# A change to a kernel

A Trainium2 kernel in raw Bass. Each change is traced through the code before it is run; then its result is given, and at the end why.

## The inputs

From the reference program:

~~~python
D_MODEL = 1024
BATCH = 1
SEQ = 512
DEPTH = 1
MLA_HEADS = 8
MLA_NOPE_DIM = 64
MLA_ROPE_DIM = 32
MLA_V_DIM = 64
MLA_Q_RANK = 256
MLA_KV_RANK = 128
MOBA_HEADS = 8
MOBA_HEAD_DIM = 64
MOBA_BLOCK = 256
MOBA_TOPK = 3
MOBA_Q_CHUNK = 32
D_FF = 4 * D_MODEL
ROPE_THETA = 10000.0
NORM_EPS = 1e-6
Q_BLOCK = 128
NEG_INF = -1e30
MLA_WIDTH = MLA_HEADS * MLA_V_DIM
MOBA_WIDTH = MOBA_HEADS * MOBA_HEAD_DIM
MIX_WIDTH = MLA_WIDTH + MOBA_WIDTH
IN_COLS = MLA_Q_RANK + MLA_KV_RANK + MLA_ROPE_DIM + 3 * MOBA_WIDTH
kernel_name = 'hymba_mla_moba_sandwich_layer'
_drawn_inputs = setup_inputs
def setup_inputs(seed: int = 0) -> dict:
    key = jax.random.key(seed)
    ks = jax.random.split(key, 14)
    def nrm(k, shape, scale):
        return jax.random.normal(k, shape, jnp.float32) * scale
    def gain(k, n):
        return 1.0 + 0.05 * jax.random.normal(k, (DEPTH, n), jnp.float32)
    return {
        'x': nrm(ks[0], (BATCH, SEQ, D_MODEL), 1.0),
        'attn_pre_g': gain(ks[1], D_MODEL),
        'w_in': nrm(ks[2], (DEPTH, D_MODEL, IN_COLS), D_MODEL ** -0.5),
        'mla_q_norm_g': gain(ks[3], MLA_Q_RANK),
        'w_mla_q_up': nrm(ks[4], (DEPTH, MLA_Q_RANK, MLA_HEADS * (MLA_NOPE_DIM + MLA_ROPE_DIM)), MLA_Q_RANK ** -0.5),
        'mla_kv_norm_g': gain(ks[5], MLA_KV_RANK),
        'w_mla_kv_up': nrm(ks[6], (DEPTH, MLA_KV_RANK, MLA_HEADS * (MLA_NOPE_DIM + MLA_V_DIM)), MLA_KV_RANK ** -0.5),
        'w_out': nrm(ks[7], (DEPTH, MIX_WIDTH, D_MODEL), MIX_WIDTH ** -0.5),
        'attn_post_g': gain(ks[8], D_MODEL),
        'mlp_pre_g': gain(ks[9], D_MODEL),
        'w_up': nrm(ks[10], (DEPTH, D_MODEL, D_FF), D_MODEL ** -0.5),
        'w_down': nrm(ks[11], (DEPTH, D_FF, D_MODEL), D_FF ** -0.5),
        'mlp_post_g': gain(ks[12], D_MODEL),
    }
def setup_inputs(seed=0):
    import zlib
    import numpy as np
    out = dict(_drawn_inputs(seed))
    spreads = {}
    factors = {}
    for name, (base, spread) in spreads.items():
        noise = np.random.default_rng([zlib.crc32(name.encode()), seed]).standard_normal(out[name].shape)
        drawn = base * np.exp(spread * noise) if base else spread * noise
        out[name] = __import__('jax').numpy.asarray(drawn.astype(out[name].dtype))
    for name, factor in factors.items():
        out[name] = (out[name] * factor).astype(out[name].dtype)
    return out
~~~

## The kernel

This version passes the check below. Parts that the changes do not touch are left out, as marked.

~~~python
from contextlib import ExitStack
import concourse.bass as bass
from concourse import mybir
F32 = mybir.dt.float32
F32R = mybir.dt.float32r
BF16 = mybir.dt.bfloat16
ALU = mybir.AluOpType
ACT = mybir.ActivationFunctionType
AX_X = mybir.AxisListType.X
P = 128
EPS = 1e-6
NEG = -1e30
NOPE, ROPE, VD = 64, 32, 64
HEADS = 8
MOBA_D = 64
TOP = 512
def build(nc, x, attn_pre_g, w_in, mla_q_norm_g, w_mla_q_up, mla_kv_norm_g, w_mla_kv_up, w_out,
          attn_post_g, mlp_pre_g, w_up, w_down, mlp_post_g, rope_table, out):
    S, D = x.shape[1], x.shape[2]
    F = w_up.shape[2]
    QR, KVR = w_mla_q_up.shape[1], w_mla_kv_up.shape[1]
    NT = S // P
    ND = D // P
    NF = F // P
    CA = QR + KVR + ROPE
    HW = HEADS * MOBA_D
    QH = NOPE + ROPE
    CW = 2048
    NH = 2 * HEADS
    SCALE = [float(QH) ** -0.5] * HEADS + [float(MOBA_D) ** -0.5] * HEADS
    assert (S, D, F, NT, CA) == (512, 1024, 4096, 4, 416)
    x_v = x[0].rearrange("(t p) d -> t p d", p=P)
    out_v = out[0].rearrange("(t p) d -> t p d", p=P)
# ... lines 34 to 38 left out
    IN_CH = [0, 1, 2, 3, 4, 5, 8, 9]
    Q_CH, KV_CH = 6, 7
    OUT_CH = [10, 11, 12, 13]
    UP_CH = 14
    DOWN_CH = UP_CH + NF // 2
    NO = len(OUT_CH)
    def w_slot(r):
        return 1 - r % 2 if r > KV_CH else r % 2
    GROUP_COLS = [(0, CA), (CA, HW), (CA + HW, HW), (CA + 2 * HW, HW)]
    TRI = NT * (NT + 1) // 2 * P
    with ExitStack() as ctx:
        def sb(name, shape, dt=F32, stack=ctx):
            return stack.enter_context(nc.sbuf_tensor(name, shape, dt))
        def sem(name):
            return ctx.enter_context(nc.semaphore(name))
        uT_hi = sb("uT_hi", [P, ND, S], F32R)
        uT_lo = sb("uT_lo", [P, ND, S], F32R)
        raw = [sb(f"w_raw{i}", [P, CW]) for i in range(2)]
        w_hi = [sb(f"w_hi{i}", [P, CW], F32R) for i in range(2)]
        w_lo = [sb(f"w_lo{i}", [P, CW], F32R) for i in range(2)]
        g_in = sb("g_in", [P, ND])
        g_up = sb("g_up", [P, ND])
        ident = sb("ident", [P, P])
        ident_b = sb("ident_b", [P, P], BF16)
        mask_b = sb("mask_b", [P, P], BF16)
        half = sb("half", [P, 1])
        stat = sb("stat", [P, 6, NT, 4])
        att = ExitStack()
        with ExitStack() as mla:
            cT_hi = sb("cT_hi", [P, 3, S], F32R, stack=mla)
            cT_lo = sb("cT_lo", [P, 3, S], F32R, stack=mla)
            wkv_hi = sb("wkv_hi", [P, HEADS * P], F32R, stack=mla)
            wkv_lo = sb("wkv_lo", [P, HEADS * P], F32R, stack=mla)
            q_nat = sb("q_nat", [P, NT, HEADS * QH], stack=mla)
        wo_hi = [sb(f"wo_hi{i}", [P, CW], F32R, stack=att) for i in range(2)]
        wo_lo = [sb(f"wo_lo{i}", [P, CW], F32R, stack=att) for i in range(2)]
        mq_nat = sb("mq_nat", [P, NT, HW], stack=att)
        mk_nat = sb("mk_nat", [P, NT, HW], stack=att)
        with ExitStack() as start:
            x_sb = sb("x_sb", [P, NT, D], stack=start)
            junk_pre = sb("junk_pre", [P, D], BF16, stack=start)
        v_hi = sb("v_hi", [P, 2, NT, HW], F32R, stack=att)
        v_lo = sb("v_lo", [P, 2, NT, HW], F32R, stack=att)
        qT_hi = [sb(f"qT_hi{i}", [P, S], F32R, stack=att) for i in range(2)]
        qT_lo = [sb(f"qT_lo{i}", [P, S], F32R, stack=att) for i in range(2)]
        kT_hi = [sb(f"kT_hi{i}", [P, S], F32R, stack=att) for i in range(2)]
        kT_lo = [sb(f"kT_lo{i}", [P, S], F32R, stack=att) for i in range(2)]
        mx = sb("mx", [P, 2, NT], stack=att)
        nb = sb("nb", [P, 2, NT], stack=att)
        rs = sb("rs", [P, 2, NT], stack=att)
        ri = sb("ri", [P, 2, NT], stack=att)
        with ExitStack() as pre:
            lat_g = sb("lat_g", [P, QR + KVR], stack=pre)
            rope_sb = sb("rope_sb", [P, NT, rope_table.shape[1]], stack=pre)
            cn = sb("cn", [P, NT, QR + KVR], stack=pre)
            kr = sb("kr", [P, NT, ROPE], stack=pre)
            krr = sb("krr", [P, NT, ROPE], stack=pre)
            rt1 = sb("rt1", [P, 2, HW], stack=pre)
            rt2 = sb("rt2", [P, 2, HW], stack=pre)
        probs = [sb(f"probs{i}", [P, TRI], stack=att) for i in range(2)]
        pT_hi = [sb(f"pT_hi{i}", [P, TRI], F32R, stack=att) for i in range(2)]
        pT_lo = [sb(f"pT_lo{i}", [P, TRI], F32R, stack=att) for i in range(2)]
        att.close()
        act_sb = sb("act_sb", [P, NF, S])
        h_sb = sb("h_sb", [P, NT, D])
        relu = sb("relu", [P, 2, S])
        a_hi = [sb(f"a_hi{i}", [P, 2, S], F32R) for i in range(2)]
        a_lo = [sb(f"a_lo{i}", [P, 2, S], F32R) for i in range(2)]
        post_g = sb("post_g", [P, D])
        un = sb("un", [P, D])
        junk_post = sb("junk_post", [P, D], BF16)
        ps = [ctx.enter_context(nc.psum_tensor(f"bank{b}", [P, TOP], F32)) for b in range(8)]
# ... lines 111 to 121 left out
        w_used = sem("w_used")
        zeroed, consts = sem("zeroed"), sem("consts")
        sq = sem("sq")
        pool_step = sem("pool_step")
# ... lines 126 to 141 left out
        kT_full, kh, kl = sem("kT_full"), sem("kh"), sem("kl")
        s_full, s_nb, s_exp = sem("s_full"), sem("s_nb"), sem("s_exp")
        s_ri, s_norm = sem("s_ri"), sem("s_norm")
        pT_full, ph, pl = sem("pT_full"), sem("ph"), sem("pl")
# ... lines 146 to 152 left out
        def p_off(t):
            return P * (t * (t + 1) // 2)
        PT_OFF = [0, TOP, 2 * TOP, 2 * TOP - P]
        def slot(i):
            return i % 2 if i < HEADS else (i // 2) % 2
        def before(i):
            return i - 2 if i <= HEADS else i - 3
        def prepared(i):
            return i < NH and (i < HEADS or i % 2 == 0)
        def preps(i):
            return i + 1 if i < HEADS else HEADS + (i - HEADS) // 2 + 1
        def qk_banks(i):
            return [(0, 1), (2, 3), (3, 6)][i] if i < 3 else (3, 7)
        S_AT = [(0, 0), (1, 0), (0, P), (2, 0)]
        S_ORDER = [3, 1, 0, 2]
        PT_AT = [(3, 0), (4, 0), (5, 0), (4, 3 * P)]
        PT_ORDER = [0, 1, 3, 2]
        PT_COPY = [(3, 0, TOP), (4, TOP, TOP), (5, 2 * TOP, 2 * P)]
        PIECE = 512
        OUT_PIECES = {i: [i - 4] if i < HEADS else [2 * i - 12, 2 * i - 11] for i in range(4, 14)}
        block = ctx.enter_context(nc.Block())
        @block.sync
        def _(sp):
            def chunk(r, src, n):
                if r - 2 in OUT_CH:
                    sp.wait_ge(wo_ready, OUT_CH.index(r - 2) + 1)
                elif r >= 2:
                    sp.wait_ge(w_ready, r - 1)
                k = src.shape[1]
                dst = raw[r % 2][:, 0:n].rearrange("p (k n) -> p k n", k=k)
                sp.dma_start(dst, src).then_inc(raw_in[r % 2], 16)
            def in_chunk(i):
                g, part = i // 2, i % 2
                c0, n = GROUP_COLS[g]
                chunk(IN_CH[i], w_in_v[:, 4 * part:4 * part + 4, c0:c0 + n], 4 * n)
            def x_half(t, b):
                w = slice(TOP * b, TOP * b + TOP)
                sp.dma_start(x_sb[:, t, w], x_v[t][:, w]).then_inc(x_in[t][b], 16)
            x_half(0, 0)
# ... lines 192 to 203 left out
            for i in range(2, 6):
                in_chunk(i)
            sp.dma_start(g_up[:, :], mlp_pre_g[0].rearrange("(k p) -> p k", p=P), allow_slow_non_contiguous=True).then_inc(g_up_in, 16)
            chunk(Q_CH, w_q_v, 2 * HEADS * QH)
            chunk(KV_CH, w_mla_kv_up.rearrange("o p n -> p o n"), HEADS * P)
# ... lines 209 to 215 left out
            sp.dma_start(post_g[:, :], attn_post_g.to_broadcast([P, D])).then_inc(g_post_in, 16)
            for j in range(2):
                chunk(UP_CH + j, w_up_v[:, :, 256 * j:256 * j + 256], CW)
            with sp.Fori(1, NF // 4) as i:
                for j in range(2):
                    sp.wait_ge(w_ready, i * 2 + (UP_CH + j - 1 - NO))
                    sp.dma_start(raw[j][:, :].rearrange("p (k n) -> p k n", k=ND),
                                 w_up_v[:, :, bass.ds(i * 512 + j * 256, 256)]).then_inc(raw_in[j], 16)
            with sp.Fori(0, NF // 4) as i:
                for j in range(2):
                    sp.wait_ge(w_ready, i * 2 + (DOWN_CH + j - 1 - NO))
                    sp.dma_start(raw[j][:, :].rearrange("p (k n) -> p k n", k=2),
                                 w_down_v[:, bass.ds(i * 4 + 2 * j, 2), :]).then_inc(raw_in[j], 16)
            sp.wait_ge(y_s, 2 * NT)
            sp.dma_start(post_g[:, :], mlp_post_g.to_broadcast([P, D])).then_inc(g_post_in, 16)
            for n in range(2 * NT):
                t, c = n // 2, TOP * (n % 2)
                sp.wait_ge(h_ready, 2 * NT + n + 1)
                sp.dma_start(out_v[t][:, c:c + TOP], h_sb[:, t, c:c + TOP]).then_inc(out_done, 16)
            sp.wait_ge(out_done, 16 * 2 * NT)
        @block.gpsimd
        def _(pool):
            nc.gpsimd.memset(ident[:, :], 0.0).then_inc(zeroed, 1)
            nc.gpsimd.memset(ident_b[:, :], 0.0).then_inc(zeroed, 1)
            nc.gpsimd.memset(mask_b[:, :], 0.0).then_inc(zeroed, 1)
            nc.gpsimd.memset(half[:, :], -0.5).then_inc(zeroed, 1)
            pool.wait_ge(zeroed, 4)
            for m in (ident, ident_b):
                nc.gpsimd.affine_select(out=m[:, :], in_=m[:, :], compare_op=ALU.not_equal, fill=1.0, base=0,
                                        pattern=[[-1, P]], channel_multiplier=1).then_inc(consts, 1)
            nc.gpsimd.affine_select(out=mask_b[:, :], in_=mask_b[:, :], compare_op=ALU.is_ge, fill=NEG, base=0,
                                    pattern=[[-1, P]], channel_multiplier=1).then_inc(consts, 1)
            own = [0]
            def step(ins):
                own[0] += 1
                ins.then_inc(pool_step, 1)
                pool.wait_ge(pool_step, own[0])
            def rms(norm, t, n, n_sq, parts=1, by=None, squared=False):
                s = stat[:, norm, t, :]
                add = EPS
                if parts == 2:
                    pool.wait_ge(sq, n_sq - 1)
                    step(nc.gpsimd.tensor_scalar(s[:, 2:3], s[:, 0:1], 1.0 / n, EPS, ALU.mult, ALU.add))
                    add = s[:, 2:3]
                pool.wait_ge(sq, n_sq)
                step(nc.gpsimd.tensor_scalar(s[:, 2:3], s[:, parts - 1:parts], 1.0 / n, add, ALU.mult, ALU.add))
                last = nc.gpsimd.tensor_tensor(s[:, 3:4], s[:, 2:3], half[:, :], ALU.pow)
                if by is not None or squared:
                    step(last)
                    last = nc.gpsimd.tensor_tensor(s[:, 3:4], s[:, 3:4], s[:, 3:4] if squared else by, ALU.mult)
                last.then_inc(rstd, 1)
            for t in range(NT):
                rms(0, t, D, t + 1)
            for t in range(NT):
                rms(1, t, QR, NT + 2 * t + 1, by=stat[:, 0, t, 3:4])
                rms(2, t, KVR, NT + 2 * t + 2, by=stat[:, 0, t, 3:4])
            for n in range(2 * NT):
                t = n % NT
                pool.wait_ge(rope_m, n + 1)
                nc.gpsimd.tensor_tensor((mq_nat, mk_nat)[n // NT][:, t, :], rt1[:, n % 2, :], rt2[:, n % 2, :],
                                        ALU.add).then_inc(roped, 1)
            def out_piece(n):
                per = CW // PIECE
                c, w = n // per, slice(PIECE * (n % per), PIECE * (n % per) + PIECE)
                s = w_slot(OUT_CH[c])
                hi, lo = (w_hi[s], w_lo[s]) if c < 2 else (wo_hi[c - 2], wo_lo[c - 2])
                pool.wait_ge(wo_hi_ready, n + 1)
                last = nc.gpsimd.tensor_tensor(lo[:, w], raw[c % 2][:, w], hi[:, w].bitcast(F32), ALU.subtract)
                if n % per == per - 1:
                    last.then_inc(wo_ready, 1)
            for i in range(NH):
                for n in OUT_PIECES.get(i - 1, []):
                    out_piece(n)
                for n, t in enumerate(S_ORDER):
                    pool.wait_ge(s_ri, 2 * i + (1 if n == 0 else 2))
                    pr = probs[i % 2][:, p_off(t):p_off(t) + P * (t + 1)]
                    nc.gpsimd.tensor_tensor(pr, pr, ri[:, i % 2, t:t + 1].to_broadcast([P, P * (t + 1)]),
                                            ALU.mult).then_inc(s_norm, 1)
            for t in range(NT):
                rms(3, t, D, 3 * NT + 2 * t + 2, parts=2)
            for t in range(NT):
                rms(4, t, D, 5 * NT + t + 1, squared=True)
            for t in range(NT):
                rms(5, t, D, 6 * NT + 2 * t + 2, parts=2)
        @block.scalar
        def _(act):
            act.dma_start(g_in[:, :], attn_pre_g[0].rearrange("(k p) -> p k", p=P), allow_slow_non_contiguous=True).then_inc(g_in_in, 16)
            SLOT_LEFT = {2: (w_used, 1), 3: (proj, NT), 4: (w_used, 2), 5: (proj, 2 * NT), 6: (w_used, 3),
                         8: (proj, 3 * NT), 9: (qup, 2 * NT), 10: (w_used, 4), 11: (proj, 4 * NT),
                         12: (kT_full, HEADS), 13: (kT_full, HEADS), 14: (w_used, 5), 15: (w_used, 6)}
            def arrived(r):
                act.wait_ge(raw_in[r % 2], 16 * (r // 2 + 1))
                if r in SLOT_LEFT:
                    act.wait_ge(*SLOT_LEFT[r])
            def hi_part(out, whole, scale=1.0):
                return nc.scalar.activation(out, whole, ACT.Copy, scale=scale)
            def in_hi(i):
                r, n = IN_CH[i], GROUP_COLS[i // 2][1]
# ... lines 314 to 325 left out
            squares = [0]
            def square(src, norm, t, col, scale=1.0):
                if squares[0]:
                    act.wait_ge(sq, squares[0])
                squares[0] += 1
                junk = junk_pre if norm <= 2 else junk_post
                nc.scalar.activation(junk[:, 0:src.shape[1]], src, ACT.Square, scale=scale,
                                     accum_out=stat[:, norm, t, col:col + 1]).then_inc(sq, 1)
            def transposed_hi(n0, t):
                for b in range(2):
                    act.wait_ge(uT_full, n0 + 2 * t + b + 1)
                    hi_part(uT_hi[:, 4 * b:4 * b + 4, P * t:P * t + P],
                            ps[2 * t + b][:, :].rearrange("p (k n) -> p k n", k=4)).then_inc(uh, 1)
            def input_hi(t, b):
                act.wait_ge(uT_full, NT * b + t + 1)
                hi_part(uT_hi[:, 4 * b:4 * b + 4, P * t:P * t + P],
                        ps[4 + t][:, :].rearrange("p (k n) -> p k n", k=4)).then_inc(uh, 1)
# ... lines 343 to 371 left out
            for i in range(2):
                hi_part(kT_hi[i][NOPE:QH, :], ps[3][0:ROPE, :]).then_inc(krh, 1)
            in_hi(5)
            arrived(Q_CH)
# ... lines 376 to 382 left out
                               ps[n][:, 0:4 * QH]).then_inc(qup_c, 1)
            for t in range(NT):
                act.wait_ge(v_full, t + 1)
                hi_part(v_hi[:, 0, t, :], ps[t][:, :]).then_inc(vh, 1)
            in_hi(7)
            def q_part(i):
                if prepared(i):
                    act.wait_ge(qT_full, preps(i))
                    if i >= 2:
                        act.wait_ge(s_full, 3 * (before(i) + 1))
                    rows = QH if i < HEADS else P
                    hi_part(qT_hi[slot(i)][0:rows, :], ps[qk_banks(i)[0]][0:rows, :]).then_inc(qh, 1)
            def k_part(i):
                if prepared(i):
                    act.wait_ge(kT_full, preps(i))
                    if i >= 2:
                        act.wait_ge(s_full, 3 * (before(i) + 1))
                    rows = NOPE if i < HEADS else P
                    hi_part(kT_hi[slot(i)][0:rows, :], ps[qk_banks(i)[1]][0:rows, :]).then_inc(kh, 1)
            def exps(i, tiles):
                if i >= 2:
                    act.wait_ge(pT_full, 3 * (i - 1))
                for t in tiles:
                    j = S_ORDER.index(t)
                    act.wait_ge(s_nb, 2 * i + (1 if j == 0 else 2))
                    b, c = S_AT[t]
                    n = P * (t + 1)
                    nc.scalar.activation(probs[i % 2][:, p_off(t):p_off(t) + n], ps[b][:, c:c + n], ACT.Exp,
                                         bias=nb[:, i % 2, t:t + 1], scale=SCALE[i],
                                         accum_out=rs[:, i % 2, t:t + 1]).then_inc(s_exp, 1)
            def p_part(i):
                if i >= 2:
                    act.wait_ge(o_full, i - 1)
                for n, (b, c, w) in enumerate(PT_COPY):
                    act.wait_ge(pT_full, 3 * i + n + 1)
                    hi_part(pT_hi[i % 2][:, c:c + w], ps[b][:, 0:w]).then_inc(ph, 1)
            def o_part(i):
                act.wait_ge(o_full, i + 1)
                r0 = VD * (i % 2)
                hi_part(uT_hi[r0:r0 + VD, i // 2, :], ps[6][0:VD, :]).then_inc(oh, 1)
            def out_piece(n):
                per = CW // PIECE
                c, w = n // per, slice(PIECE * (n % per), PIECE * (n % per) + PIECE)
                if n % per == 0:
                    arrived(OUT_CH[c])
                hi = w_hi[w_slot(OUT_CH[c])] if c < 2 else wo_hi[c - 2]
                hi_part(hi[:, w], raw[OUT_CH[c] % 2][:, w]).then_inc(wo_hi_ready, 1)
            for i in (0, 1):
                q_part(i)
                k_part(i)
            exps(0, S_ORDER)
            for t in range(NT):
                if t == 3:
# ... lines 436 to 442 left out
            for i in range(1, NH + 2):
# ... lines 444 to 459 left out
                if i + 1 < NH:
                    exps(i + 1, S_ORDER[n:])
            def mlp_hi(j, r, gains=True):
                act.wait_ge(raw_in[j], (r - j) * 8 + 16)
                if gains:
                    for k in range(ND):
                        w = slice(256 * k, 256 * k + 256)
                        last = hi_part(w_hi[1 - j][:, w], raw[j][:, w], g_up[:, k:k + 1])
                else:
                    last = hi_part(w_hi[1 - j][:, :], raw[j][:, :])
                last.then_inc(wh_ready, 1)
            act.wait_ge(g_up_in, 16)
            for j in range(2):
                act.wait_ge(*SLOT_LEFT[UP_CH + j])
                mlp_hi(j, UP_CH + j)
            def y_squares(norm, n, t, scale=1.0):
                for b in range(2):
                    act.wait_ge(y_full, 2 * n + b + 1)
                    square(ps[2 * t + b][:, :], norm, t, b, scale)
            for t in range(NT):
                y_squares(3, t, t)
# ... lines 481 to 483 left out
            for t in range(NT):
                square(h_sb[:, t, :], 4, t, 0)
            def up_step(i, first=False, last=False):
                for j in range(2):
                    if not (first and j == 0):
                        act.wait_ge(up_full, i * 4 + 2 * j)
                        mlp_hi(1 - j, i * 2 + (UP_CH + j + 1), not (last and j == 1))
                    for m in range(2):
                        act.wait_ge(up_full, i * 4 + (2 * j + m + 1))
                        if not (first and j == 0):
                            act.wait_ge(a_ready, i * 4 + (2 * j + m - 1))
                        nc.scalar.activation(relu[:, m, :], ps[2 * j + m][:, :], ACT.Relu).then_inc(relu_c, 1)
            up_step(0, first=True)
            act.wait_ge(a_ready, 2)
            hi_part(a_hi[0][:, :, :], act_sb[:, 0:2, :]).then_inc(ah, 1)
# ... lines 499 to 501 left out
            def down_hi(j, c):
                mlp_hi(j, c + DOWN_CH, False)
                hi_part(a_hi[j][:, :, :], act_sb[:, bass.ds(c * 2, 2), :]).then_inc(ah, 1)
# ... lines 505 to 515 left out
        def _(dve):
            own = [0]
            def step(ins):
                own[0] += 1
                ins.then_inc(dve_step, 1)
                dve.wait_ge(dve_step, own[0])
            def lo_part(out, whole, hi):
                return nc.vector.tensor_tensor(out, whole, hi.bitcast(F32), ALU.subtract)
            def lo_scaled(out, whole, scale, hi):
                return nc.vector.scalar_tensor_tensor(out=out, in0=whole, scalar=scale, in1=hi.bitcast(F32),
                                                      op0=ALU.mult, op1=ALU.subtract)
            def in_lo(i):
                r, n = IN_CH[i], GROUP_COLS[i // 2][1]
                dve.wait_ge(*((first_h, 1) if i == 0 else (wh_ready, r + 1)))
                for k in range(4):
                    if i == 0 and k >= 1:
                        last.then_inc(first_ready, 1)
                        dve.wait_ge(*((first_h, k + 1) if k < 3 else (wh_ready, 1)))
                    w, kg = slice(n * k, n * k + n), 4 * (i % 2) + k
                    last = lo_scaled(w_lo[w_slot(r)][:, w], raw[r % 2][:, w], g_in[:, kg:kg + 1], w_hi[w_slot(r)][:, w])
                last.then_inc(w_ready, 1)
            def transposed_lo(n0, t):
                for b in range(2):
                    dve.wait_ge(uh, n0 + 2 * t + b + 1)
                    sl = (slice(None), slice(4 * b, 4 * b + 4), slice(P * t, P * t + P))
                    lo_part(uT_lo[sl], ps[2 * t + b][:, :].rearrange("p (k n) -> p k n", k=4), uT_hi[sl]).then_inc(ul, 1)
            def input_lo(t, b):
                dve.wait_ge(uh, NT * b + t + 1)
                sl = (slice(None), slice(4 * b, 4 * b + 4), slice(P * t, P * t + P))
                lo_part(uT_lo[sl], ps[4 + t][:, :].rearrange("p (k n) -> p k n", k=4), uT_hi[sl]).then_inc(ul, 1)
# ... lines 546 to 558 left out
            for t in range(NT):
                dve.wait_ge(kr_c, t + 1)
                for norm, c0, n in ((1, 0, QR), (2, QR, KVR)):
                    dve.wait_ge(rstd, NT + 2 * t + norm)
                    nc.vector.scalar_tensor_tensor(out=cn[:, t, c0:c0 + n], in0=ps[t][:, c0:c0 + n],
                                                   scalar=stat[:, norm, t, 3:4], in1=lat_g[:, c0:c0 + n],
                                                   op0=ALU.mult, op1=ALU.mult).then_inc(cn_ready, 1)
            dve.wait_ge(tab_in, 16)
            cosM, sinM = rope_sb[:, :, 0:32], rope_sb[:, :, 32:96]
            cosL, sinL = rope_sb[:, :, 96:112], rope_sb[:, :, 112:144]
            def pairs(a, d):
                return a.rearrange("p t (s d) -> p t s d", s=2, d=d)
            k4 = pairs(kr[:, :, :], 16)
            m1 = rt1[:, 0, 0:NT * ROPE].rearrange("p (t s d) -> p t s d", t=NT, s=2)
            m2 = rt2[:, 0, 0:NT * ROPE].rearrange("p (t s d) -> p t s d", t=NT, s=2)
            nc.vector.tensor_tensor(m1, k4, cosL.unsqueeze(2).to_broadcast([P, NT, 2, 16]), ALU.mult)
            nc.vector.tensor_tensor(m2[:, :, 0, :], k4[:, :, 1, :], sinL[:, :, 0:16], ALU.mult)
            step(nc.vector.tensor_tensor(m2[:, :, 1, :], k4[:, :, 0, :], sinL[:, :, 16:32], ALU.mult))
            nc.vector.tensor_tensor(pairs(krr[:, :, :], 16), m1, m2, ALU.add).then_inc(krr_ready, 1)
            dve.wait_ge(krr_ready, 1)
            def rotate(n):
# ... lines 580 to 587 left out
                def product(o, i, table, g):
                    return nc.vector.scalar_tensor_tensor(out=o, in0=i, scalar=r, op0=ALU.mult, op1=ALU.mult,
                                                          in1=table.unsqueeze(1).to_broadcast([P, g, 32]))
                product(o1, ps[4 + t][:, :].rearrange("p (g d) -> p g d", d=32), cosM[:, t, :], 2 * HEADS)
# ... lines 592 to 601 left out
            for i in range(2):
                lo_part(kT_lo[i][NOPE:QH, :], ps[3][0:ROPE, :], kT_hi[i][NOPE:QH, :]).then_inc(krl, 1)
            in_lo(5)
            dve.wait_ge(wh_ready, Q_CH + 1)
# ... lines 606 to 611 left out
            in_lo(6)
            dve.wait_ge(roped, 2 * NT)
            for t in range(NT):
                dve.wait_ge(qup_c, 2 * t + 2)
                q4 = q_nat[:, t, :].rearrange("p (h c) -> p h c", c=QH)[:, :, NOPE:QH].rearrange("p h (s d) -> p h s d", s=2)
                m1 = rt1[:, t % 2, 0:HEADS * ROPE].rearrange("p (h s d) -> p h s d", h=HEADS, s=2)
                m2 = rt2[:, t % 2, 0:HEADS * ROPE].rearrange("p (h s d) -> p h s d", h=HEADS, s=2)
                cs = cosL[:, t, :].unsqueeze(1).unsqueeze(1).to_broadcast([P, HEADS, 2, 16])
                nc.vector.tensor_tensor(m1, q4, cs, ALU.mult)
                for s in range(2):
                    last = nc.vector.tensor_tensor(m2[:, :, s, :], q4[:, :, 1 - s, :],
                                                   sinL[:, t, 16 * s:16 * s + 16].unsqueeze(1).to_broadcast([P, HEADS, 16]),
                                                   ALU.mult)
                step(last)
                nc.vector.tensor_tensor(q4, m1, m2, ALU.add).then_inc(q_roped, 1)
            for t in range(NT):
                dve.wait_ge(vh, t + 1)
                lo_part(v_lo[:, 0, t, :], ps[t][:, :], v_hi[:, 0, t, :]).then_inc(vl, 1)
            in_lo(7)
            def maxes(i, tiles):
                for t in tiles:
                    n = S_ORDER.index(t)
                    b, c = S_AT[t]
                    dve.wait_ge(s_full, 3 * i + min(n + 1, 3))
                    last = nc.vector.reduce_max(mx[:, i % 2, t:t + 1], ps[b][:, c:c + P * (t + 1)], AX_X)
                    if n in (0, 3):
                        step(last)
                        w = slice(t, t + 1) if n == 0 else slice(0, 3)
                        nc.vector.tensor_scalar(nb[:, i % 2, w], mx[:, i % 2, w], -SCALE[i], None,
                                                ALU.mult).then_inc(s_nb, 1)
            def inverse_sums(i):
                for n, w in enumerate((slice(3, 4), slice(0, 3))):
                    dve.wait_ge(s_exp, NT * i + (1, NT)[n])
                    if i >= 2:
                        dve.wait_ge(s_norm, NT * (i - 1))
                    nc.vector.reciprocal(ri[:, i % 2, w], rs[:, i % 2, w]).then_inc(s_ri, 1)
            def q_part(i):
                if prepared(i):
                    dve.wait_ge(qh, preps(i))
                    rows = QH if i < HEADS else P
                    s = slot(i)
                    lo_part(qT_lo[s][0:rows, :], ps[qk_banks(i)[0]][0:rows, :], qT_hi[s][0:rows, :]).then_inc(ql, 1)
            def k_part(i):
                if prepared(i):
                    dve.wait_ge(kh, preps(i))
                    rows = NOPE if i < HEADS else P
                    s = slot(i)
                    lo_part(kT_lo[s][0:rows, :], ps[qk_banks(i)[1]][0:rows, :], kT_hi[s][0:rows, :]).then_inc(kl, 1)
            def p_part(i):
                for n, (b, c, w) in enumerate(PT_COPY):
                    dve.wait_ge(ph, 3 * i + n + 1)
                    lo_part(pT_lo[i % 2][:, c:c + w], ps[b][:, 0:w], pT_hi[i % 2][:, c:c + w]).then_inc(pl, 1)
            def o_part(i):
                dve.wait_ge(oh, i + 1)
                r0 = VD * (i % 2)
                lo_part(uT_lo[r0:r0 + VD, i // 2, :], ps[6][0:VD, :], uT_hi[r0:r0 + VD, i // 2, :]).then_inc(ol, 1)
# ... lines 668 to 682 left out
            for i in range(1, NH + 2):
# ... lines 684 to 695 left out
                if i >= 2:
                    o_part(i - 2)
            def mlp_lo(j, r, gains=True):
                dve.wait_ge(wh_ready, r + (1 - NO))
                if gains:
                    for k in range(ND):
                        w = slice(256 * k, 256 * k + 256)
                        last = lo_scaled(w_lo[1 - j][:, w], raw[j][:, w], g_up[:, k:k + 1], w_hi[1 - j][:, w])
                else:
                    last = lo_part(w_lo[1 - j][:, :], raw[j][:, :], w_hi[1 - j][:, :])
                last.then_inc(w_ready, 1)
            for j in range(2):
                mlp_lo(j, UP_CH + j)
            halves = [0]
            def scaled(norm, t, n_sq, n_rstd, n_g, by=None):
                dve.wait_ge(g_post_in, n_g)
                for b in range(2):
                    w = slice(TOP * b, TOP * b + TOP)
                    if halves[0] >= 2:
                        dve.wait_ge(h_ready, halves[0] - 1)
                    halves[0] += 1
                    dve.wait_ge(sq, n_sq + b)
                    if by is None:
                        last = nc.vector.tensor_tensor(un[:, w], ps[2 * t + b][:, :], post_g[:, w], ALU.mult)
                    else:
                        last = nc.vector.scalar_tensor_tensor(out=un[:, w], in0=ps[2 * t + b][:, :], scalar=by,
                                                              in1=post_g[:, w], op0=ALU.mult, op1=ALU.mult)
                    last.then_inc(y_s, 1)
                dve.wait_ge(rstd, n_rstd)
                for b in range(2):
                    w = slice(TOP * b, TOP * b + TOP)
                    dve.wait_ge(y_s, halves[0] - 1 + b)
                    nc.vector.scalar_tensor_tensor(out=h_sb[:, t, w], in0=un[:, w], scalar=stat[:, norm, t, 3:4],
                                                   in1=h_sb[:, t, w], op0=ALU.mult, op1=ALU.add).then_inc(h_ready, 1)
            for t in range(NT):
                dve.wait_ge(h_in[t], 16)
# ... lines 732 to 734 left out
            transposed_lo(2 * NT, NT - 1)
            def up_step(i, first=False, last=False):
                for j in range(2):
                    if not (first and j == 0):
                        mlp_lo(1 - j, i * 2 + (UP_CH + j + 1), not (last and j == 1))
                    for m in range(2):
                        dve.wait_ge(relu_c, i * 4 + (2 * j + m + 1))
                        nc.vector.tensor_tensor(act_sb[:, bass.ds(i * 4 + (2 * j + m), 1), :], relu[:, m:m + 1, :],
                                                relu[:, m:m + 1, :], ALU.mult).then_inc(a_ready, 1)
            def down_a(j, c):
                dve.wait_ge(ah, c + 1)
                lo_part(a_lo[j][:, :, :], act_sb[:, bass.ds(c * 2, 2), :], a_hi[j][:, :, :]).then_inc(al, 1)
# ... lines 747 to 751 left out
            def down_lo(j, c):
                mlp_lo(j, c + DOWN_CH, False)
                down_a(j, c)
# ... lines 755 to 761 left out
        def _(pe):
            def mm3(out, lh, ll, rh, rl, start, stop):
                nc.tensor.matmul(out, lh, rh, start=start, stop=False)
                nc.tensor.matmul(out, lh, rl, start=False, stop=False)
                return nc.tensor.matmul(out, ll, rh, start=False, stop=stop)
            def transposes(src, t):
                for k in range(ND):
                    last = nc.tensor.transpose(ps[2 * t + k // 4][:, P * (k % 4):P * (k % 4) + P],
                                               src[:, t, P * k:P * k + P], ident[:, :])
                    if k % 4 == 3:
                        last.then_inc(uT_full, 1)
# ... lines 773 to 791 left out
            def input_half(t, b):
                pe.wait_ge(x_in[t][b], 16)
                if b == 1:
                    pe.wait_ge(ul, t + 1)
                for k in range(4):
                    c = TOP * b + P * k
                    last = nc.tensor.transpose(ps[4 + t][:, P * k:P * k + P], x_sb[:, t, c:c + P], ident[:, :])
                last.then_inc(uT_full, 1)
            def warm(n):
                for _ in range(n):
                    nc.tensor.matmul(ps[0][:, 0:P], ident_b[:, :], ident_b[:, :], start=True, stop=True)
            def before_latents(part, t):
                n = NT * part + t
                for m in {0: (0, 1), 1: (2, 3)}.get(n, (n + 2,)):
                    if m < 2 * NT:
                        input_half(m % NT, m // NT)
                    if m == 0:
                        warm(24)
                pe.wait_ge(ul, n + 1)
            pe.wait_ge(consts, 3)
            warm(12)
            group(0, before_latents)
            group(1, lambda part, t: None)
            pe.wait_ge(cn_ready, 2 * NT)
            for j in range(3):
                for t in range(NT):
                    last = nc.tensor.transpose(ps[j][:, P * t:P * t + P], cn[:, t, P * j:P * j + P], ident[:, :])
                last.then_inc(cT_full, 1)
            pe.wait_ge(krr_ready, 1)
            for t in range(NT):
                last = nc.tensor.transpose(ps[3][0:ROPE, P * t:P * t + P], krr[:, t, :], ident[:, :])
            last.then_inc(krT_full, 1)
            group(2, lambda part, t: part == 0 and pe.wait_ge(rope_m, t + 1))
# ... lines 825 to 827 left out
            for n in range(2 * NT):
# ... lines 829 to 831 left out
                for k in range(2):
                    w = slice(HEADS * QH * k + 4 * QH * hf, HEADS * QH * k + 4 * QH * (hf + 1))
                    last = mm3(ps[n][:, 0:4 * QH], cT_hi[:, k, P * t:P * t + P], cT_lo[:, k, P * t:P * t + P],
                               w_hi[Q_CH % 2][:, w], w_lo[Q_CH % 2][:, w], k == 0, k == 1)
                last.then_inc(qup, 1)
# ... lines 837 to 839 left out
            for t in range(NT):
                pe.wait_ge(qup_c, t + 1)
                last = mm3(ps[t][:, :].rearrange("p (h c) -> p h c", c=VD), cT_hi[:, 2, P * t:P * t + P],
                           cT_lo[:, 2, P * t:P * t + P], wv_hi, wv_lo, True, True)
                last.then_inc(v_full, 1)
            def q_prep(i):
                if prepared(i):
# ... lines 847 to 855 left out
                    for t in range(NT):
                        last = nc.tensor.transpose(ps[b][0:rows, P * t:P * t + P], src[:, t, c0:c0 + rows], ident[:, :])
                    last.then_inc(qT_full, 1)
            def k_prep(i):
                if prepared(i):
                    b = qk_banks(i)[1]
                    if i in (2, 3):
                        pe.wait_ge(vl, NT + i + 1)
                    elif i > 3:
                        pe.wait_ge(kl, preps(i) - 1)
                    if i < HEADS:
                        w = slice(P * i, P * i + P)
                        last = mm3(ps[b][:, :], wkv_hi[:, w], wkv_lo[:, w], cT_hi[:, 2, :], cT_lo[:, 2, :], True, True)
                    else:
                        c0 = MOBA_D * (i - HEADS)
                        for t in range(NT):
                            last = nc.tensor.transpose(ps[b][:, P * t:P * t + P], mk_nat[:, t, c0:c0 + P], ident[:, :])
                    last.then_inc(kT_full, 1)
            def scores(i):
                pe.wait_ge(kl, 2 if i == 0 else preps(i))
                s, r = slot(i), slice(0, QH)
                if i >= HEADS:
                    r = slice(MOBA_D * (i % 2), MOBA_D * (i % 2) + MOBA_D)
                for n, t in enumerate(S_ORDER):
                    b, c = S_AT[t]
                    if i >= 1:
                        pe.wait_ge(s_exp, NT * (i - 1) + (n + 1 if n < 2 else NT))
                    w, tok = P * (t + 1), slice(P * t, P * t + P)
                    mm3(ps[b][:, c:c + w], qT_hi[s][r, tok], qT_lo[s][r, tok], kT_hi[s][r, 0:w], kT_lo[s][r, 0:w],
                        True, False)
                    last = nc.tensor.matmul(ps[b][:, c + w - P:c + w], ident_b[:, :], mask_b[:, :], start=False, stop=True)
                    if n != 2:
                        last.then_inc(s_full, 1)
            def before_values(part, t):
                if part == 0:
                    pe.wait_ge(qup_c, NT + t + 1)
                elif t == 0:
                    for i in (0, 1):
                        q_prep(i)
                        k_prep(i)
                elif t == 2:
                    scores(0)
                elif t == 3:
                    q_prep(2)
                    scores(1)
                    k_prep(2)
            group(3, before_values)
            def probs_T(i):
                pe.wait_ge(s_norm, NT * (i + 1))
                for k in PT_ORDER:
                    b, c = PT_AT[k]
                    if k == 0:
                        j = max(j for j in range(min(i + 3, NH)) if prepared(j))
                        pe.wait_ge(ql, preps(j))
                    if i == 0 and k == 0:
# ... lines 911 to 913 left out
                    for t in range(k, NT):
                        last = nc.tensor.transpose(ps[b][:, c + P * (t - k):c + P * (t - k) + P],
                                                   probs[i % 2][:, p_off(t) + P * k:p_off(t) + P * k + P], ident[:, :])
                    if k != 1:
                        last.then_inc(pT_full, 1)
            def weighted(i):
                pe.wait_ge(pl, 3 * (i + 1))
                if i >= 1:
                    pe.wait_ge(ol, i)
                g, vc = i // HEADS, slice(VD * (i % HEADS), VD * (i % HEADS) + VD)
                for k in range(NT):
                    w = slice(PT_OFF[k], PT_OFF[k] + P * (NT - k))
                    out_k, stop = ps[6][:, P * k:TOP], k == NT - 1
                    last = mm3(out_k[0:VD], v_hi[:, g, k, vc], v_lo[:, g, k, vc], pT_hi[i % 2][:, w], pT_lo[i % 2][:, w], k == 0, stop)
                last.then_inc(o_full, 1)
            def out_rows(t, b, c, kk):
                tok, k = slice(P * t, P * t + P), 2 * c + kk
                s = w_slot(OUT_CH[c])
                hi, lo = (w_hi[s], w_lo[s]) if c < 2 else (wo_hi[c - 2], wo_lo[c - 2])
                w = slice(D * kk + TOP * b, D * kk + TOP * b + TOP)
                return mm3(ps[2 * t + b][:, :], uT_hi[:, k, tok], uT_lo[:, k, tok], hi[:, w], lo[:, w], k == 0, k == ND - 1)
            def out_tile(t, c):
                for kk in range(2):
                    for b in range(2):
                        last = out_rows(t, b, c, kk)
                return last
            def out_early(c):
                pe.wait_ge(wo_ready, c + 1)
                pe.wait_ge(s_exp, NT * NH)
                pe.wait_ge(ol, 4 * (c + 1))
                out_tile(0, c)
# ... lines 945 to 969 left out
            for t in range(NT):
# ... lines 971 to 975 left out
                if t >= 1:
                    pe.wait_ge(h_ready, 2 * t)
                    transposes(h_sb, t - 1)
            def up_block(bank, j, m, tok):
                for k in range(ND):
                    w = slice(256 * k + P * m, 256 * k + P * m + P)
                    last = mm3(ps[bank][:, tok], w_hi[1 - j][:, w], w_lo[1 - j][:, w], uT_hi[:, k, tok], uT_lo[:, k, tok],
                               k == 0, k == ND - 1)
                return last
            A, B = slice(0, 2 * P), slice(2 * P, 4 * P)
# ... lines 986 to 1002 left out
            def down_rows(t, b, j, kk, start, stop):
                tok = slice(P * t, P * t + P)
                w = slice(D * kk + TOP * b, D * kk + TOP * b + TOP)
                return mm3(ps[2 * t + b][:, :], a_hi[j][:, kk, tok], a_lo[j][:, kk, tok], w_hi[1 - j][:, w], w_lo[1 - j][:, w],
                           start, stop)
            def down_chunk(j, c, first=False):
                pe.wait_ge(w_ready, c + (DOWN_CH + 1 - NO))
                pe.wait_ge(al, c + 1)
                for t in ((2, 3, 0, 1) if first else range(NT)):
                    if first and t < 2:
                        pe.wait_ge(relu_c, NF - 2 * (1 - t))
                    for kk in range(2):
                        for b in range(2):
                            last = down_rows(t, b, j, kk, first and kk == 0, False)
                last.then_inc(w_used, 1)
            down_chunk(0, 0, True)
            down_chunk(1, 1)
            with pe.Fori(1, NF // 4 - 1) as i:
                down_chunk(0, i * 2)
                down_chunk(1, i * 2 + 1)
            def last_rows(t, j, b):
                for kk in range(2):
                    last = down_rows(t, b, j, kk, False, j == 1 and kk == 1)
                return last
            pe.wait_ge(w_ready, DOWN_CH - NO + NF // 2 - 1)
            pe.wait_ge(al, NF // 2 - 1)
            for t in (0, 1):
                for b in range(2):
                    last_rows(t, 0, b)
            pe.wait_ge(w_ready, DOWN_CH - NO + NF // 2)
            pe.wait_ge(al, NF // 2)
            for t in range(NT):
                for b in range(2):
                    if t >= 2:
                        last_rows(t, 0, b)
                    last_rows(t, 1, b).then_inc(y_full, 1)
def rope_constants(seq):
    import numpy as np
    cols = []
    for half in (MOBA_D // 2, ROPE // 2):
        inv = (np.float32(1.0) / np.float32(10000.0) ** (np.arange(half, dtype=np.float32) / np.float32(half))).astype(np.float32)
        ang = (np.arange(seq, dtype=np.float32)[:, None] * inv[None, :]).astype(np.float32)
        c, s = np.cos(ang).astype(np.float32), np.sin(ang).astype(np.float32)
        cols += [c, -s, s]
    return np.ascontiguousarray(np.concatenate(cols, axis=1))
NAMES = ["x", "attn_pre_g", "w_in", "mla_q_norm_g", "w_mla_q_up", "mla_kv_norm_g", "w_mla_kv_up", "w_out",
         "attn_post_g", "mlp_pre_g", "w_up", "w_down", "mlp_post_g"]
def kernel(**inputs):
    import numpy as np
    import concourse.bacc as bacc
    from concourse.bass_utils import run_bass_kernel_spmd
    nc = bacc.Bacc("TRN2", target_bir_lowering=False, num_devices=1)
    arrays = {name: np.ascontiguousarray(inputs[name]) for name in NAMES}
    arrays["rope_table"] = rope_constants(arrays["x"].shape[1])
    args = [nc.dram_tensor(f"in_{name}", a.shape, mybir.dt.from_np(a.dtype), kind="ExternalInput").ap()
            for name, a in arrays.items()]
    out = nc.dram_tensor("out", arrays["x"].shape, F32, kind="ExternalOutput").ap()
    build(nc, *args, out)
    r = run_bass_kernel_spmd(nc, [{f"in_{name}": a for name, a in arrays.items()}], core_ids=[0])
    return r.results[0]["out"]
~~~

## The check

Each version is built for the chip and then run in the instruction-level simulator with its race detector on. The run must end, and the outputs must be finite and agree with the reference within bounds. A version can fail by a data race, a semaphore race, a deadlock, NaN or inf, wrong values, a read of memory that it has not written, or a refusal by the build. The simulator fills memory that was never written with NaN and refuses most reads of bytes that still belong to an earlier tile.

## Change 1, to the kernel above

~~~diff
--- before.py
+++ after.py
@@ -6,7 +6,6 @@
 BF16 = mybir.dt.bfloat16
 ALU = mybir.AluOpType
 ACT = mybir.ActivationFunctionType
-AX_X = mybir.AxisListType.X
 P = 128
 EPS = 1e-6
 NEG = -1e30
@@ -60,7 +59,7 @@
         g_up = sb("g_up", [P, ND])
         ident = sb("ident", [P, P])
         ident_b = sb("ident_b", [P, P], BF16)
-        mask_b = sb("mask_b", [P, P], BF16)
+        mask = sb("mask", [P, TOP])
         half = sb("half", [P, 1])
         stat = sb("stat", [P, 6, NT, 4])
         att = ExitStack()
@@ -83,7 +82,6 @@
         qT_lo = [sb(f"qT_lo{i}", [P, S], F32R, stack=att) for i in range(2)]
         kT_hi = [sb(f"kT_hi{i}", [P, S], F32R, stack=att) for i in range(2)]
         kT_lo = [sb(f"kT_lo{i}", [P, S], F32R, stack=att) for i in range(2)]
-        mx = sb("mx", [P, 2, NT], stack=att)
         nb = sb("nb", [P, 2, NT], stack=att)
         rs = sb("rs", [P, 2, NT], stack=att)
         ri = sb("ri", [P, 2, NT], stack=att)
@@ -237,13 +235,13 @@
         def _(pool):
             nc.gpsimd.memset(ident[:, :], 0.0).then_inc(zeroed, 1)
             nc.gpsimd.memset(ident_b[:, :], 0.0).then_inc(zeroed, 1)
-            nc.gpsimd.memset(mask_b[:, :], 0.0).then_inc(zeroed, 1)
+            nc.gpsimd.memset(mask[:, :], 0.0).then_inc(zeroed, 1)
             nc.gpsimd.memset(half[:, :], -0.5).then_inc(zeroed, 1)
             pool.wait_ge(zeroed, 4)
             for m in (ident, ident_b):
                 nc.gpsimd.affine_select(out=m[:, :], in_=m[:, :], compare_op=ALU.not_equal, fill=1.0, base=0,
                                         pattern=[[-1, P]], channel_multiplier=1).then_inc(consts, 1)
-            nc.gpsimd.affine_select(out=mask_b[:, :], in_=mask_b[:, :], compare_op=ALU.is_ge, fill=NEG, base=0,
+            nc.gpsimd.affine_select(out=mask[:, TOP - P:], in_=mask[:, TOP - P:], compare_op=ALU.is_ge, fill=NEG, base=0,
                                     pattern=[[-1, P]], channel_multiplier=1).then_inc(consts, 1)
             own = [0]
             def step(ins):
@@ -404,11 +402,11 @@
                     act.wait_ge(pT_full, 3 * (i - 1))
                 for t in tiles:
                     j = S_ORDER.index(t)
-                    act.wait_ge(s_nb, 2 * i + (1 if j == 0 else 2))
+                    act.wait_ge(s_nb, NT * i + j + 1)
                     b, c = S_AT[t]
                     n = P * (t + 1)
                     nc.scalar.activation(probs[i % 2][:, p_off(t):p_off(t) + n], ps[b][:, c:c + n], ACT.Exp,
-                                         bias=nb[:, i % 2, t:t + 1], scale=SCALE[i],
+                                         bias=nb[:, i % 2, t:t + 1], scale=-1.0,
                                          accum_out=rs[:, i % 2, t:t + 1]).then_inc(s_exp, 1)
             def p_part(i):
                 if i >= 2:
@@ -633,12 +631,12 @@
                     n = S_ORDER.index(t)
                     b, c = S_AT[t]
                     dve.wait_ge(s_full, 3 * i + min(n + 1, 3))
-                    last = nc.vector.reduce_max(mx[:, i % 2, t:t + 1], ps[b][:, c:c + P * (t + 1)], AX_X)
-                    if n in (0, 3):
-                        step(last)
-                        w = slice(t, t + 1) if n == 0 else slice(0, 3)
-                        nc.vector.tensor_scalar(nb[:, i % 2, w], mx[:, i % 2, w], -SCALE[i], None,
-                                                ALU.mult).then_inc(s_nb, 1)
+                    if i >= 2:
+                        dve.wait_ge(s_exp, NT * (i - 2) + n + 1)
+                    s = ps[b][:, c:c + P * (t + 1)]
+                    nc.vector.tensor_tensor_reduce(out=s, in0=s, in1=mask[:, TOP - P * (t + 1):], scale=-SCALE[i],
+                                                   scalar=-NEG, op0=ALU.add, op1=ALU.min,
+                                                   accum_out=nb[:, i % 2, t:t + 1]).then_inc(s_nb, 1)
             def inverse_sums(i):
                 for n, w in enumerate((slice(3, 4), slice(0, 3))):
                     dve.wait_ge(s_exp, NT * i + (1, NT)[n])
@@ -881,9 +879,8 @@
                     if i >= 1:
                         pe.wait_ge(s_exp, NT * (i - 1) + (n + 1 if n < 2 else NT))
                     w, tok = P * (t + 1), slice(P * t, P * t + P)
-                    mm3(ps[b][:, c:c + w], qT_hi[s][r, tok], qT_lo[s][r, tok], kT_hi[s][r, 0:w], kT_lo[s][r, 0:w],
-                        True, False)
-                    last = nc.tensor.matmul(ps[b][:, c + w - P:c + w], ident_b[:, :], mask_b[:, :], start=False, stop=True)
+                    last = mm3(ps[b][:, c:c + w], qT_hi[s][r, tok], qT_lo[s][r, tok], kT_hi[s][r, 0:w], kT_lo[s][r, 0:w],
+                               True, True)
                     if n != 2:
                         last.then_inc(s_full, 1)
             def before_values(part, t):
@@ -1051,7 +1048,7 @@
     import numpy as np
     import concourse.bacc as bacc
     from concourse.bass_utils import run_bass_kernel_spmd
-    nc = bacc.Bacc("TRN2", target_bir_lowering=False, num_devices=1)
+    nc = bacc.Bacc("TRN2", target_bir_lowering=False, num_devices=1, dynamic_dma_scratch_size=1024)
     arrays = {name: np.ascontiguousarray(inputs[name]) for name in NAMES}
     arrays["rope_table"] = rope_constants(arrays["x"].shape[1])
     args = [nc.dram_tensor(f"in_{name}", a.shape, mybir.dt.from_np(a.dtype), kind="ExternalInput").ap()
~~~

### Trace

1. The diff, hunk by hunk.
   - `AX_X` goes.
   - `mask_b` [128,128] BF16 becomes `mask` [128,512] fp32.
   - `mx` goes.
   - Pool's memset and `affine_select` now act on `mask`, the select on its last 128 columns.
   - `exps` waits for `s_nb` at `NT * i + j + 1` and uses `scale=-1.0`.
   - `maxes` becomes one `tensor_tensor_reduce` per tile. It writes PSUM in place and `nb`, with one `s_nb` increment each and an added wait on `s_exp`.
   - `scores` drops the mask matmul and closes its group in `mm3`.
   - Bacc gets `dynamic_dma_scratch_size=1024`.

2. Names and space. The only printed uses of `AX_X`, `mx` and `mask_b` are in replaced lines. Per partition, `mask` takes 2048 bytes against 256, about 1.8 KiB more, and `mx` gives back 32. The Trainium skill describes a 16 KiB scratch kept for descriptors that GpSimd generates. Every printed DMA is issued by `sp` or `act`, so a smaller scratch takes nothing from them. The full SBUF total is not formed here, but growth is small and the scratch shrinks by more.

3. Mask contents. The memset zeroes all 512 columns and counts toward `zeroed` 4, so the select reads written bytes. Its slice is columns 384..511, with value p - j kept where >= 0, otherwise -1e30. For t=0 the operand is `mask[:, 384:]`, width 128. For t=1 it is 256:, width 256; for t=3 it is 0:, width 512. Each width equals P*(t+1), and the triangle sits on the last 128 columns, where the old matmul added it.

4. Is `mask` ordered before DVE reads it? The select is the third increment of `consts`. PE executes `pe.wait_ge(consts, 3)` before any scores, and DVE waits for `s_full` from those scores. The chain Pool, PE, DVE closes this.

5. Arithmetic. A tile becomes y = (s + mask) * -SCALE, and `nb` = min(1e30, min y). With SCALE 0.125 a masked y is 1.25e29, below the 1e30 seed, and finite. A row always holds its diagonal, so the minimum is the negated scaled maximum. Exp then computes exp(-y + nb) = exp(SCALE*s - max): 1 at the maximum and 0 at masked columns. Values agree with the old form.

6. Operand legality. `in0` and `out` are fp32 PSUM, `in1` is SBUF and `accum_out` is SBUF. The skill allows VectorE one PSUM tensor input and 4-byte writes there. Input and output are the same access pattern, so no shifted overlap arises. Both SBUF operands start at partition 0.

7. PE groups. `mm3(..., True, True)` opens with start and ends with stop. In bank 0, t=0 (n=2) occupies columns 0..127 and t=2 (n=3) columns 128..511. The second start clears written-bits of the bank, but t=0's group is finished and its data remains. For n=2 no increment is sent. The n=3 increment covers both, because matmuls complete in program order.

8. Counts on `s_full`. Head 0 reaches 1 after t=3, 2 after t=1, 3 after t=2. DVE waits 1, 2, 3, 3; head 7 waits 22, 23, 24, 24; head 15 waits 46, 47, 48, 48. All are met.

9. Reuse of `nb`. At i=2, n=0 the wait is `s_exp` >= 1; at i=15, n=3 it is 13*4+4 = 56. Each is the exp of the same tile two heads earlier, the reader of that column. The removed `step` calls take their own waits with them, since `own` advances only inside `step`.

10. PE overwriting a tile. `scores(i)` waits for `s_exp` 4(i-1)+1 for bank 2, +2 for bank 1, +4 for both tiles in bank 0. Each exp follows DVE's write through `s_nb`, so PE never meets DVE or ACT in these banks.

11. New `s_nb` counts. Old: 2 per head, with tiles t=1, 0, 2 all released by the second. New, head 0: t=3 at 1, t=1 at 2, t=0 at 3, t=2 at 4. Head 8: 33, 34, 35, 36; head 15: 61 to 64. Arithmetic agrees with one increment per tile in `S_ORDER`. Calls of `maxes` and `exps` are partly left out, but the counts hold for any split that keeps this order.

12. Does releasing each tile separately keep the engines apart by bank? `S_AT = [(0, 0), (1, 0), (0, P), (2, 0)]` puts t=3 in bank 2, t=1 in bank 1, and both t=0 and t=2 in bank 0. After t=0's reduce, `s_nb` is 4i+3, and ACT passes its wait for j=2 and reads `ps[0][:, 0:128]`. DVE's next tile is t=2, which waits for `s_full` 3i+3, already met by t=0's own wait, and for `s_exp` 4(i-2)+4, two heads old. It then reads and writes `ps[0][:, 128:512]`. Nothing makes DVE wait for ACT's exp of t=0, or ACT wait for 4i+4.

13. Following that for head 0. With `s_full` at 3, DVE finishes t=0 and sends `s_nb` 3. ACT, having done t=3 and t=1 or finishing them, starts Exp on bank 0 while DVE may be running the 384-column pass over the same bank, on all 128 partitions. The columns are disjoint, yet the skill's PSUM page says two engines on one bank and quadrant collide whatever the address, and that colliding reads come back wrong and writes are mostly dropped. The old wait of 2i+2 for t=0 came after both maxima of bank 0, which kept them apart. If ACT is late with t=3 and t=1, overlap can be missed on a given schedule, but no semaphore orders the pair in any head.

14. Weighing. Mask placement, arithmetic, `nb` reuse, written-bits and semaphore totals close. The remaining fault is bank 0: ACT's Exp of t=0 against DVE's in-place reduce of t=2, unordered in each of 16 heads. No earlier deadlock, wrong value or unwritten read appears. The forecast is a PSUM bank conflict reported in the first heads; the main doubt is whether the check judges PSUM by bank or by bytes, since the columns are disjoint.

Verdict before the run: it fails with a data race (chance of passing: 30 in 100).

### Result

The version failed with a data race.

~~~text
PsumBankConflict: PSUM bank conflict (core 0): Activation READ(bank0) and the earlier DVE WRITE(bank0) both use PSUM bank 0, partitions 0-31, and nothing orders them: the earlier instruction is DVE instruction #114 and engine Activation is only synchronized with DVE instructions through #113.
Prior Instruction I-1517 : DVE TENSOR_TENSOR_REDUCE_ADD_MIN wait:S[s_full]>=3 out=[dt.float32@bank0_set+128:[[512, 128], [1, 384]], dt.float32@nb_set+2:[[8, 128], [1, 1]]] in=[dt.float32@bank0_set+128:[[512, 128], [1, 384]], dt.float32@mask_set+128:[[512, 128], [1, 384]], 1000000000000000000000000000000, -0.10206207261596575] isa_opcode=174 verify=True op_name=TENSOR_TENSOR_REDUCE_ADD_MIN rd1_en=True subdim=0 shape=CustomDveShape.TTSS imm2=0.0 row=1 perf_max=0 stateful=False 
Current Instruction I-671 : ACT Activation wait:S[s_nb]>=3 out=[dt.float32@probs0_set:[[1280, 128], [1, 128]], dt.float32@rs_set:[[8, 128], [1, 1]]] in=[dt.float32@bank0_set:[[512, 128], [1, 128]], dt.float32@nb_set:[[8, 128], [1, 1]], -1, 0] func=ActivationFunctionType.Exp  update:S[s_exp]++1
~~~

## Trying a fix

Steps 12 and 13 found this fault. The Activation at `S[s_nb]>=3` reads bank 0 columns 0-127, ordered only through DVE #113; #114 writes columns 128-511. In `exps`, both bank-0 tiles must wait for head `i`'s fourth increment; `j` 0 and 1 have separate banks.

~~~diff
--- before.py
+++ after.py
@@ -403,5 +403,5 @@
                 for t in tiles:
                     j = S_ORDER.index(t)
-                    act.wait_ge(s_nb, NT * i + j + 1)
+                    act.wait_ge(s_nb, NT * i + (j + 1 if j < 2 else NT))
                     b, c = S_AT[t]
                     n = P * (t + 1)
~~~

Head 0 now waits for 1, 2, 4, 4 and head 15 for 61, 62, 64, 64, so both bank-0 reductions end before either Exp there. The old code held all but the first tile for both bank-0 maxima, so no stricter dependency, and likely no deadlock, arises in the left-out loops. No space is added. What remains is a fault the conflict hid, perhaps in the in-place reduction or its values. Chance of passing: 86 in 100.

The patched version passed the check.

The run confirms that the wait for all four increments clears the conflict and that the check reports no second fault behind it; the patched version was not run on a chip. The patch cures the fault: Exp of t=0 now follows the reduce of t=2. It gives up the overlap of those two, which shared bank 0, and keeps the in-place reduce and the early release of t=3 and t=1.

## Why change 1 failed

The rule is in the Trainium skill's PSUM page: two engines may not use one bank and quadrant at once, whatever the address. Before the change, `2 * i + (1 if j == 0 else 2)` held both bank 0 tiles until after both maxima. That page reports error 1004 and mostly wrong reads on trn2, so when the two overlap a chip can raise the error and both engines can read wrong values (not run).

The trace in hindsight. The forecast was right, and steps 12 and 13 decided it.

Step 13 fits this pair only in part: its dropped writes do not apply, since the PSUM page says that a write colliding only with a read landed intact, and ACT only reads bank 0 here. The recounted `s_nb` values in step 11, the `s_full` waits in step 8 and the mask widths in step 3 hold.

The doubt in step 14, bank or bytes, is settled: the check judges by bank. Step 11, and the claim of steps 12 to 14 for all 16 heads, rested on calls of `maxes` and `exps` partly left out; the message shows the fault in head 0. Step 2 left the SBUF total unformed; the failing version ran in the simulator, so space was no obstacle. The patched version passed with the new arithmetic of step 5 in place, so its outputs agree with the reference within bounds.

To carry over. When one semaphore increment for several PSUM tiles is split into one per tile, check which tiles share a bank and quadrant: a consumer released after the first tile can meet the producer engine on the second, even in disjoint columns.
